# A change to a kernel

A Trainium2 kernel in Tile for eight cores. Each change is traced through the code before it is run; then its result is given, and at the end why.

## The inputs

From the reference program:

~~~python
D_MODEL = 1024
BATCH = 1
SEQ = 256
DEPTH = 1
DEC_BATCH = 1
DEC_SEQ = 2048
PAST_LEN = 512
GRID_W = 64
N_HEADS_GLA = 4
HEAD_DK = 128
HEAD_DV = 256
GLA_KDIM = N_HEADS_GLA * HEAD_DK
GLA_VDIM = N_HEADS_GLA * HEAD_DV
GATE_RANK = 16
GATE_NORM = 16.0
CHUNK = 64
N_FGROUPS = 4
FGROUP_CH = 128
FOURIER_DIM = N_FGROUPS * FGROUP_CH
ROPE_BASE = 10000.0
EPS = 1e-6
IN_DIM = 2 * GLA_KDIM + 2 * GLA_VDIM + 2 * GATE_RANK + 2 * FOURIER_DIM + 2 * D_MODEL
kernel_name = "hybrid_gla_fnet_diffusion_step"
_drawn_inputs = setup_float32
def setup_float32(seed: int = 0) -> dict:
    key = jax.random.key(0)
    ks = jax.random.split(key, 24)
    f32 = jnp.float32
    nrm = lambda k, shape, s: jax.random.normal(k, shape, f32) * s
    st_shape = (DEC_BATCH, DEPTH, N_HEADS_GLA, HEAD_DK, HEAD_DV)
    return {
        "x_prompt": nrm(ks[0], (BATCH, SEQ, D_MODEL), 1.0),
        "x_sample": nrm(ks[1], (DEC_BATCH, DEC_SEQ, D_MODEL), 1.0),
        "state_gla_fwd": nrm(ks[2], st_shape, 1.0),
        "state_gla_bwd": nrm(ks[3], st_shape, 1.0),
        "c": nrm(ks[4], (DEC_BATCH, D_MODEL), 1.0),
        "c_ctx": nrm(ks[5], (D_MODEL,), 1.0),
        "w_ada": nrm(ks[6], (DEPTH, D_MODEL, 3 * D_MODEL), 0.5 * D_MODEL ** -0.5),
        "b_ada": nrm(ks[7], (DEPTH, 3 * D_MODEL), 0.02),
        "norm_g": 1.0 + nrm(ks[8], (DEPTH, D_MODEL), 0.02),
        "w_in": nrm(ks[9], (DEPTH, D_MODEL, IN_DIM), D_MODEL ** -0.5),
        "w_alpha_fwd": nrm(ks[10], (DEPTH, GATE_RANK, GLA_KDIM), GATE_RANK ** -0.5),
        "b_alpha_fwd": nrm(ks[11], (DEPTH, GLA_KDIM), 0.02),
        "w_alpha_bwd": nrm(ks[12], (DEPTH, GATE_RANK, GLA_KDIM), GATE_RANK ** -0.5),
        "b_alpha_bwd": nrm(ks[13], (DEPTH, GLA_KDIM), 0.02),
        "gla_norm_g": 1.0 + nrm(ks[14], (DEPTH, HEAD_DV), 0.02),
        "w_four": nrm(ks[15], (DEPTH, N_FGROUPS, FGROUP_CH, FGROUP_CH), FGROUP_CH ** -0.5),
        "w_proj_a": nrm(ks[16], (DEPTH, GLA_VDIM, D_MODEL), GLA_VDIM ** -0.5),
        "w_proj_b": nrm(ks[17], (DEPTH, FOURIER_DIM, D_MODEL), FOURIER_DIM ** -0.5),
        "w_out": nrm(ks[18], (DEPTH, D_MODEL, D_MODEL), D_MODEL ** -0.5),
        "final_norm_g": 1.0 + nrm(ks[19], (D_MODEL,), 0.02),
    }
def setup_float32(seed=0):
    import zlib
    import numpy as np
    out = dict(_drawn_inputs(seed))
    spreads = {}
    factors = {'state_gla_fwd': 8.0,
     'state_gla_bwd': 8.0,
     'b_alpha_fwd': 5.591,
     'b_alpha_bwd': 5.597,
     'gla_norm_g': 8.0,
     'final_norm_g': 2.835}
    for name, (base, spread) in spreads.items():
        noise = np.random.default_rng([zlib.crc32(name.encode()), seed]).standard_normal(out[name].shape)
        drawn = base * np.exp(spread * noise) if base else spread * noise
        out[name] = __import__('jax').numpy.asarray(drawn.astype(out[name].dtype))
    for name, factor in factors.items():
        out[name] = (out[name] * factor).astype(out[name].dtype)
    return out
def setup_inputs():
    return {k: jnp.asarray(v).astype(jnp.bfloat16) for k, v in setup_float32(0).items()}
~~~

## The kernel

This version passes the check below. Parts that the changes do not touch are left out, as marked.

~~~python
import math
import ml_dtypes
import numpy as np
from concourse import bass, mybir
from concourse.libnrt import (
    PhysicalAddress,
    get_dma_mask_from_physical,
    logical_to_physical_core_id,
)
F32 = mybir.dt.float32
BF = mybir.dt.bfloat16
U16 = mybir.dt.uint16
ACT = mybir.ActivationFunctionType
ALU = mybir.AluOpType
POOL = mybir.EngineType.Pool
SP = mybir.EngineType.SP
PE = mybir.EngineType.PE
ACTE = mybir.EngineType.Activation
DVE = mybir.EngineType.DVE
EPS = 1e-6
D = 1024
NB = 9
NT = NB * 128
TT = 288
KC = 8
# ... lines 26 to 41 left out
def _bf(a):
    return np.ascontiguousarray(np.asarray(a, dtype=np.float64).astype(ml_dtypes.bfloat16))
# ... lines 44 to 60 left out
def _rope():
    n_freq = 32
    freqs = 10000.0 ** (-np.arange(n_freq) / n_freq)
    t = np.arange(2048)
    ang = np.stack([(t // 64)[:, None] * freqs, (t % 64)[:, None] * freqs], axis=1)
    c, s = np.cos(ang), np.sin(ang)
    cf = np.stack([c, c], axis=2).reshape(2048, 128)
    sf = np.stack([-s, s], axis=2).reshape(2048, 128)
    tab = np.stack([cf, sf], axis=1)
    return _bf(tab.reshape(2, 8, 128, 2, 128).transpose(0, 2, 1, 3, 4))
def _dft(n, half, cols):
    out = []
    for s in range(2):
        k = 2 * np.arange(cols) + s
        t = np.arange(half)
        ph = 2 * np.pi * ((t[:, None] * k[None, :]) % n) / n
        sc = 1.0 / math.sqrt(n * 128)
        out.append(np.stack([np.cos(ph) * sc, -np.sin(ph) * sc], axis=1))
    return np.stack(out)
def _peer(arm, rank):
    logical = arm.logical - arm.logical % 8 + rank
    phys = logical_to_physical_core_id(logical, arm.node_id_4, trn_type="TRN2")
    mask = get_dma_mask_from_physical(int(arm) % 128, phys)
    return PhysicalAddress.from_phys(phys, node_id=arm.node_id_4), mask
def _pair_masks(arm, me):
    out, used = {}, 0
    for dst in sorted(range(8), key=lambda r: (r // 4 == me // 4, r)):
        pa, m = _peer(arm, dst)
        e = [i for i in range(16) if (m & ~used) >> i & 1][:2]
        mk = sum(1 << i for i in e)
        used |= mk
        out[dst] = (pa, mk)
    return out
EVEN, ODD = [0, 2, 4, 6], [1, 3, 5, 7]
def kernel(tc, ins, outs):
# ... lines 96 to 118 left out
    with (
        tc.tile_pool(name="cst", bufs=1) as P,
        tc.tile_pool(name="big", bufs=5) as BIG,
        tc.tile_pool(name="rot", bufs=2) as R,
        tc.tile_pool(name="dr", bufs=1, space=bass.MemoryType.DRAM) as DR,
        tc.tile_pool(name="ps", bufs=7, space=bass.MemoryType.PSUM) as PS,
        tc.tile_pool(name="px", bufs=1, space=bass.MemoryType.PSUM) as PX,
    ):
        def ps(shape, dt=F32):
            return PS.tile(shape, dt, name="ps", tag="ps")
        def big(shape):
            return BIG.tile(shape, BF, name="big", tag="big")
        def ct(shape, dt, name, tag=None):
            return P.tile(shape, dt, name=name, tag=tag or name)
        def k1(shape, dt, name):
            return R.tile(shape, dt, name=name, tag="k1", bufs=8)
        def row(name):
            return R.tile([128, D], BF, name=name, tag="row", bufs=4)
# ... lines 137 to 139 left out
        xgp = ct([128, 4, KC, 32], BF, "xgp")
        up = ct([128, NT], BF, "up")
        rst = ct([128, 2, 256], BF, "rst")
        oA = [ct([128, 4, 2, 160], BF, "oA0"), ct([128, 4, 2, 128], BF, "oA1")]
        fA = ct([128, 4, 2, 128], BF, "fA")
        fAp = ct([128, 4, 2, 16], BF, "fAp")
        yd = DR.tile([8, 128, D], BF, name="yd")
        yw = [DR.tile([8, 64, D], BF, name=f"yw{i}") for i in range(2)]
        yp = DR.tile([8, 32, D], BF, name="yp")
        yst = DR.tile([8, 128, 256], BF, name="yst")
        with tc.collective(
            replica_groups=[list(range(8))],
            shared_outs=[
                allr[:], xg0[:], xg1[:], xgp[:], up[:], rst[:], oA[0][:], oA[1][:], fA[:], fAp[:],
                yd[:], yw[0][:], yw[1][:], yp[:], yst[:],
            ],
            sems=17,
        ) as cc, tc.manual_schedule(engines={PE, POOL, ACTE, DVE, SP}):
            (
                s_ada, s_x0, s_x1, s_xp, s_u, s_st, s_oa, s_ob, s_f, s_fp, s_y0, s_y1, s_y2, s_y3, s_ys, s_adl, s_xl,
            ) = cc.sems
            crow = ct([64, 128], BF, "crow")
            nc.vector.memset(crow[:], 0.0)
            cst = ct([128, 9 * 128 + 5], BF, "cst")
            xt = [ct([128, D], BF, f"xt{i}") for i in range(3)]
            w_ada = ct([128, KC, 384], BF, "w_ada")
            wa_src = ins["w_ada"][0].rearrange("(k p) n -> p k n", p=128)
            w1 = ct([128, KC, 544], BF, "w1")
            wu = ct([128, KC, 128], BF, "wu")
            wz = ct([128, 512], BF, "wz", "fst")
            nc.vector.memset(wz[:], 0.0)
            nc.sync.dma_start(out=crow[0:8, :], in_=ins["c"][0].rearrange("(k p) -> k p", p=128))
            nc.scalar.dma_start(out=crow[8:16, :], in_=ins["c_ctx"].rearrange("(k p) -> k p", p=128))
            nc.scalar.dma_start(out=cst[:, 0:128], in_=consts[:, 0:128])
            nc.sync.dma_start(out=xt[0][:], in_=ins["x_sample"][0, 0:128, :])
            nc.sync.dma_start(out=w_ada[:, 4:8, :], in_=wa_src[:, 4:8, :])
            nc.scalar.dma_start(out=w_ada[:, 0:4, :], in_=wa_src[:, 0:4, :])
# ... lines 177 to 204 left out
            def after(inst, dep):
                tc.add_manual_dep(
                    inst.ins if hasattr(inst, "ins") else inst,
                    (dep.ins if hasattr(dep, "ins") else dep).name,
                    mybir.DependencyInfo(mybir.DependencyClass.Sync, mybir.DependencyReason.DATA),
                    reason="order",
                )
# ... lines 212 to 215 left out
            nc.vector.memset(ln_scl[:], math.log(scl))
            def rsqrt(o, i, scale, np_=128, bias=0.0):
                nc.scalar.activation(o, i, ACT.Ln, bias=epst[0:np_, :], scale=scale)
                nc.scalar.activation(o, o, ACT.Exp, bias=bias, scale=-0.5)
            def warm(n):
                pw_ = ps([128, 512])
                for _ in range(n):
                    nc.tensor.matmul(pw_[:], wz[:, 0:128], wz[:], start=True, stop=True)
# ... lines 224 to 229 left out
            xs_ = [row("xs") for _ in range(3)]
            def xsq(b, np_):
                if b == 1:
                    nc.vector.scalar_tensor_tensor(
                        xs_[b][:], xt[b][:], 1.0, xt[b][:], ALU.mult, ALU.mult, accum_out=ss[:, b : b + 1]
                    )
                else:
                    nc.scalar.activation(
                        xs_[b][0:np_, :], xt[b][0:np_, :], ACT.Square, accum_out=ss[0:np_, b : b + 1]
                    )
            def xscale(b, np_):
                nc.vector.tensor_scalar(xs_[b][0:np_, :], xt[b][0:np_, :], rs[0:np_, b : b + 1], None, ALU.mult)
            def xtr(b, np_):
                pt = ps([128, KC, 128], BF)
                for k in range(KC):
                    nc.tensor.transpose(
                        pt[:, k, 0:np_], xs_[b][0:np_, k * 128 : (k + 1) * 128], ident[0:np_, 0:np_]
                    )
                return pt
            def xevac(b, pt, np_):
                a_ = nc.scalar.copy(xh[b][:, 0:4, :], pt[:, 0:4, 0:np_])
                v_ = nc.vector.tensor_copy(xh[b][:, 4:8, :], pt[:, 4:8, 0:np_])
                return a_, v_
# ... lines 253 to 306 left out
            gr = nc.vector.tensor_tensor(arow[:, 1, :], af[:], arow[:, 0, :], ALU.subtract)
            inc = cc.remote_dma_broadcast_einops(
                allr[:], arow[:], remote_sem=s_ada, repeat="R p h f -> S p R h f", local_sem=s_adl
            )
            cc.wait_inc(s_ada, inc, acquire=[allr[:]])
            xsq(1, 128)
            i_ = nc.sync.dma_start(out=w1[:, :, 0:256], in_=w_in[:, :, bass.ds(grp * 256 + 1024, 256)])
            after(i_, gr)
            nc.sync.dma_start(out=w1[:, :, 288:416], in_=w_in[:, :, bass.ds(grp * 128, 128)])
            w1_last = nc.sync.dma_start(out=w1[:, :, 416:544], in_=w_in[:, :, bass.ds(grp * 128 + 512, 128)])
            nc.sync.dma_start(out=rope[:], in_=rope_t[bass.ds(hs, 1)].rearrange("o p b c f -> p (o b) c f"))
            nc.sync.dma_start(out=wal[0:16, 0:128], in_=ins["w_alpha_fwd"][0])
            nc.sync.dma_start(out=wal[16:32, 128:256], in_=ins["w_alpha_bwd"][0])
            nc.sync.dma_start(out=wal[32:33, 0:128], in_=ins["b_alpha_fwd"][:, :])
            nc.sync.dma_start(out=wal[32:33, 128:256], in_=ins["b_alpha_bwd"][:, :])
            warm(5)
            rsqrt(rs[:, 1:2], ss[:, 1:2], 1.0 / D)
            xsq(2, 32)
            rsqrt(rs[0:32, 2:3], ss[0:32, 2:3], 1.0 / D, 32)
            xscale(1, 128)
            pt1 = xtr(1, 128)
            xscale(2, 32)
            ptp = xtr(2, 32)
            warm(4)
            p = ps([128, 16], BF)
            nc.tensor.transpose(p[:], crow[32:48, :], ident[32:48, 32:48])
            nrm = ct([128, 16], F32, "nrm")
            nc.vector.tensor_copy(nrm[:], p[:])
            pa_ = ps([128, 18, 2])
            for r in range(6):
                for h in range(2):
                    nc.tensor.matmul(
                        pa_[:, 3 * r : 3 * r + 3, :].rearrange("p j c -> p (j c)"), allr[:, r, h, :],
                        ident[0:6, 0:6], start=h == 0, stop=h == 1,
                    )
            sh = ct([128, KC, 2], F32, "sh")
            sca = ct([128, KC, 2], F32, "sca")
            nc.vector.scalar_tensor_tensor(
                sca[:], pa_[:, 8:16, :], 1.0,
                nrm[:, 0:8].rearrange("p (k o) -> p k o", o=1).broadcast_to([128, KC, 2]),
                ALU.add, ALU.mult,
            )
            nc.vector.tensor_copy(sh[:], pa_[:, 0:8, :])
            hT = ct([128, KC, NT], BF, "hT")
            hTt = ct([128, KC, TT], BF, "hTt")
            def aff(eng, o, i, k, cnd):
                return eng.tensor_scalar(
                    o, i, sca[:, k, cnd : cnd + 1], sh[:, k, cnd : cnd + 1], ALU.mult, ALU.add
                )
            cc.wait_inc(s_x0, 16, acquire=[xg0[:]])
            for k in range(KC):
                o_ = hT[:, k, 0:1024].rearrange("p (r i t) -> p r i t", r=4, i=2)[:, :, 0, :]
                if k in (2, 4, 7):
                    nc.scalar.activation(
                        o_, xg0[:, :, k, :], ACT.Identity, bias=sh[:, k, 0:1], scale=sca[:, k, 0:1]
                    )
                else:
                    aff(nc.vector, o_, xg0[:, :, k, :], k, 0)
            for i_ in xevac(1, pt1, 128):
                after(i_, w1_last)
            xevac(2, ptp, 32)
            send_x(1, xg1, s_x1)
            send_x(2, xgp, s_xp)
            cc.wait_inc(
                s_adl, nc.gpsimd.remote_dma_broadcast_local_sem_inc, acquire_for_writing=[arow[:]],
                block_collective=True,
            )
            cc.wait_inc(s_xl, 16, acquire_for_writing=[xh[0][:]], block_collective=True)
            v_ = ct([128, NB, 256], BF, "v")
            sga = ct([128, NB, 256], BF, "sga")
# ... lines 377 to 386 left out
            def bl(t, b0, n, st):
                return t[:, b0 : b0 + (n - 1) * st + 1 : st]
# ... lines 389 to 421 left out
            def gaunit(bs):
                pg = ps([128, 2, 256])
                for i, b in enumerate(bs):
                    for k in range(KC):
                        nc.tensor.matmul(
                            pg[:, i, :], hT[:, k, b * 128 : (b + 1) * 128], wga[:, k, :],
                            start=k == 0, stop=k == KC - 1,
                        )
                nc.scalar.activation(sga[:, bs[0] : bs[-1] + 1, :], pg[:, 0 : len(bs), :], ACT.Silu)
            def rtr(b):
                pr_ = ps([33, 128], BF)
                nc.tensor.transpose(pr_[:], rn_of[b][:], ident)
                nc.scalar.copy(rT[:, b, :], pr_[:])
            def gates(bs):
# ... lines 436 to 440 left out
                ab = R.tile([128, 2, 256], F32, name="gab")
# ... lines 442 to 448 left out
            def umat(bs):
                n = len(bs)
                st = bs[1] - bs[0] if n > 1 else 1
                pu = ps([128, 4, 128])
                for k in range(KC):
                    mv = bl(hT[:, k, :].rearrange("p (b t) -> p b t", b=NB), bs[0], n, st)
                    nc.tensor.matmul(pu[:, 0:n, :], wu[:, k, :], mv, start=k == 0, stop=k == KC - 1)
                nc.scalar.copy(bl(uo[:].rearrange("p (b t) -> p b t", b=NB), bs[0], n, st), pu[:, 0:n, :])
# ... lines 457 to 459 left out
            px_ = PX.tile([128, 37], F32, name="px")
# ... lines 461 to 493 left out
            AB = ua[:, NT : 3 * NT].rearrange("p (b c f) -> p b c f", b=NB, c=2)
            fS = ct([128, 1026], BF, "fS")
            fTp = ct([128, 8, 16], BF, "fTp")
            def abmat(b0, n):
                pab = ps([128, 2, 256])
                for i in range(n):
                    nc.tensor.matmul(
                        pab[:, i, :], um[:, (b0 + i) * 128 : (b0 + i + 1) * 128], csw[:], start=True, stop=True
                    )
                cp = nc.scalar.copy if n == 1 else nc.vector.tensor_copy
                cp(AB[:, b0 : b0 + n, :, :].rearrange("p b c f -> p b (c f)"), pab[:, 0:n, :])
# ... lines 505 to 524 left out
            main(2)
            cc.wait_inc(s_x1, 16, acquire=[xg1[:]])
            gx = ct([128, 1], BF, "gx")
            gate_x = nc.gpsimd.tensor_copy(gx[:], xg1[:, 0, 0, 0:1])
            for k in range(KC):
# ... lines 530 to 532 left out
                )
            def bulk(out, in_, gate=None):
                i_ = nc.sync.dma_start(out=out, in_=in_)
                if gate is not None:
                    after(i_, gate)
# ... lines 538 to 557 left out
            rtr(2)
            cc.wait_inc(s_xp, 16, acquire=[xgp[:]])
            for k in range(KC):
                aff(
# ... lines 562 to 581 left out
            pw = ps([128, 256])
            nc.tensor.matmul(pw[:, 0:128], Ccos, wfour[:], start=True, stop=True)
            nc.tensor.matmul(pw[:, 128:256], Csin, wfour[:], start=True, stop=True)
            nc.vector.tensor_copy(csw[:], pw[:])
            main(5)
            rtr(1)
            decays(EVEN)
            rtr(3)
            cc.wait_inc(s_u, 8, acquire=[up[:]])
            um_inst = nc.vector.scalar_tensor_tensor(um, uo[:], sgn, up[:], ALU.mult, ALU.add)
            wmg = []
            gate = um_inst
            for u in range(4):
                t = big([128, KC, 512])
                bulk(t[:], w_in[:, :, 4128 + 512 * u : 4128 + 512 * (u + 1)], gate)
                gate = None
                wmg.append(t)
            fgb = ct([128, D], BF, "fgb")
            bulk(fgb[:], ins["final_norm_g"].rearrange("(o d) -> o d", o=1).broadcast_to([128, D]))
            xw = ct([128, 2, 512], BF, "xw", "xt1")
            xm = ct([128, 1024], BF, "xm", "xt2")
            xq, fgq, fgw = xm[:, 0:256], xm[:, 256:512], xm[:, 512:1024]
            for c in range(4):
                cs_ = slice(256 * c, 256 * (c + 1))
                bulk(xq[32 * c : 32 * c + 32, :], ins["x_prompt"][0][:, cs_])
                bulk(
                    fgq[32 * c : 32 * c + 32, :],
                    ins["final_norm_g"][cs_].rearrange("(o d) -> o d", o=1).broadcast_to([32, 256]),
                )
            for c in range(2):
                cs_ = slice(512 * c, 512 * (c + 1))
                bulk(
                    xw[64 * c : 64 * c + 64, :, :],
                    ins["x_sample"][0, 128:256, cs_].rearrange("(w t) f -> t w f", w=2),
                )
                bulk(
                    fgw[64 * c : 64 * c + 64, :],
                    ins["final_norm_g"][cs_].rearrange("(o d) -> o d", o=1).broadcast_to([64, 512]),
                )
            wgb = big([128, KC, 512])
            bulk(wgb[:], w_in[:, :, 3616:4128])
            wpb = big([128, 4, D])
            bulk(wpb[:], ins["w_proj_b"][0].rearrange("(k p) n -> p k n", p=128))
            wpa, wo = [], []
            for lst, nm in ((wpa, "w_proj_a"), (wo, "w_out")):
                for u in range(2):
                    t = big([128, KC, 512])
                    bulk(t[:], ins[nm][0].rearrange("(k p) n -> p k n", p=128)[:, :, 512 * u : 512 * (u + 1)])
                    lst.append(t)
            main(7)
            rtr(5)
# ... lines 633 to 649 left out
            def dftblk(tb):
                mv = dftu[tb // 4][:, tb % 4]
                nc.tensor.matmul(pP[:], AB[:, tb, 0, :], mv[:, 0, :], start=tb == 0, stop=tb == 7)
                nc.tensor.matmul(pQ[:], AB[:, tb, 1, :], mv[:, 1, :], start=tb == 0, stop=tb == 7)
# ... lines 654 to 661 left out
            Qs = R.tile([128, 512], F32, name="Qs", tag="gab")
# ... lines 663 to 684 left out
            def dstates(d, pair):
                pd = ps([128, 2, 256])
                for i, n in enumerate(pair):
                    nc.tensor.matmul(pd[:, i, :], ke[d][:, n, :], v_[:, n, :], start=True, stop=True)
                    pds[d, n] = pd[:, i, :]
# ... lines 690 to 719 left out
            th = ct([128, 16, TT], BF, "th", "w1")
            def mgunit(obs, lo, n):
                pm = ps([128, len(obs), n])
                for i, ob in enumerate(obs):
                    for k in range(KC):
                        nc.tensor.matmul(
                            pm[:, i, :], wmg[ob // 4][:, k, (ob % 4) * 128 : (ob % 4 + 1) * 128],
                            hTt[:, k, lo : lo + n], start=k == 0, stop=k == KC - 1,
                        )
                nc.scalar.activation(th[:, obs[0] : obs[-1] + 1, lo : lo + n], pm[:], ACT.Tanh, scale=0.5)
            def gbunit(obs, lo, n):
                pm = ps([128, len(obs), n])
                for i, ob in enumerate(obs):
                    for k in range(KC):
                        nc.tensor.matmul(
                            pm[:, i, :], wgb[:, k, ob * 128 : (ob + 1) * 128], hTt[:, k, lo : lo + n],
                            start=k == 0, stop=k == KC - 1,
                        )
                nc.scalar.activation(gbs[:, obs[0] : obs[-1] + 1, lo : lo + n], pm[:], ACT.Silu)
            def grp(n_obs, m):
                return [list(range(i, min(i + m, n_obs))) for i in range(0, n_obs, m)]
# ... lines 741 to 757 left out
            for arm in tc.SwitchCoreId([POOL], n=256):
# ... lines 759 to 764 left out
                )
            cc.wait_inc(s_st, 8, acquire=[rst[:]])
            gaunit([8])
            for o in range(12):
# ... lines 769 to 786 left out
            for n in range(8):
                for d in range(2):
                    pos = n if d == 0 else 7 - n
                    if pos == 0:
                        nc.vector.tensor_scalar(Sb[:, n, d, :], Ini[:, d, :], ex[:, d, 0, 0:1], None, ALU.mult)
                    else:
                        nc.vector.scalar_tensor_tensor(
                            Sb[:, n, d, :], Ini[:, d, :], cdm[:, d, pos : pos + 1], Lm[:, n, d, :], ALU.mult, ALU.add
                        )
            for d in range(2):
                nc.vector.scalar_tensor_tensor(
                    fst[:, d, :], Inp[:, d, :], ex[:, d, 8, 1:2], pdS[:, d, :], ALU.mult, ALU.add
                )
            ssq = ct([128, NB], F32, "ssq")
            ro = ct([128, NB], F32, "ro")
            ogs = {}
            def outp(bs):
                n = len(bs)
                b0 = bs[0]
                po = ps([128, 2, 256])
                for i, b in enumerate(bs):
                    nc.tensor.matmul(po[:, i, :], sT[:, b, :], v_[:, b, :], start=True, stop=False)
                    nc.tensor.matmul(po[:, i, :], qd[0][:, b, :], Sb[:, b, 0, :], start=False, stop=False)
                    nc.tensor.matmul(po[:, i, :], qd[1][:, b, :], Sb[:, b, 1, :], start=False, stop=True)
                for i, b in enumerate(bs):
                    jk = k1([128, 256], BF, "jk")
                    nc.scalar.activation(jk[:], po[:, i, :], ACT.Square, accum_out=ssq[:, b : b + 1])
                rr = bl(ro, b0, n, 2)
                rsqrt(rr, bl(ssq, b0, n, 2), scl * scl / 256, bias=ln_scl[:])
                for i, b in enumerate(bs):
                    og = k1([128, 256], BF, "og")
                    nc.vector.scalar_tensor_tensor(
                        og[:], po[:, i, :], ro[:, b : b + 1], sga[:, b, :], ALU.mult, ALU.mult
                    )
                    ogs[b] = og
            def otr(bs):
                b0 = bs[0]
                pt = ps([128, 2, 2, 128], BF)
                for i, b in enumerate(bs):
                    for h in range(2):
                        nc.tensor.transpose(pt[:, i, h, :], ogs[b][:, h * 128 : (h + 1) * 128], ident)
                for h in range(2):
                    g_ = nrm[:, 8 + h : 9 + h]
                    if b0 < 8:
                        nc.vector.tensor_scalar(
                            oT[b0 % 2][:, b0 // 2 : b0 // 2 + 2, h, 0:128], pt[:, :, h, :], g_, None, ALU.mult
                        )
                    else:
                        nc.vector.tensor_scalar(
                            oT[0][:, :, h, 128:160], pt[:, 0, h, :].rearrange("p (d f) -> p d f", d=4),
                            g_, None, ALU.mult,
                        )
            def send_o(w, sem):
                for arm in tc.SwitchCoreId([POOL], n=256):
                    me = arm.logical % 8
                    tr = []
                    for d in range(4):
                        pa, m = _peer(arm, me // 4 * 4 + d)
                        tr.append(
                            bass.RemoteDMATransfer(
                                dma_engine_mask=0xF << (4 * d),
                                srcs=[oT[w][:, d].rearrange("p h t -> p (h t)")],
                                dsts=[
                                    bass.Dst(
                                        oA[w][:, me % 4].rearrange("p h t -> p (h t)"),
                                        rid=pa.rid, pnc=pa.pnc, write_sem=sem.sem,
                                    )
                                ],
                            )
                        )
                    cc.remote_dma_fused(tr)
                cc.wait_inc(sem, 16, acquire=[oA[w][:]])
            gbf = allr[:, 5:8, 0, :]
            gbc = ct([128, D], BF, "gbc")
            gbm = ct([128, 768], BF, "gbm")
            gbq, gbw = gbm[:, 0:256], gbm[:, 256:768]
            cc.wait_inc(s_fp, 16, acquire=[fAp[:]])
            cc.wait_inc(s_f, 16, acquire=[fA[:]])
            def fmul(c0, n, src):
                nc.vector.tensor_tensor(
                    fg[:, :, c0 : c0 + n].rearrange("p g (m s) -> p g s m", s=2), src,
                    gbs[:, :, c0 : c0 + n].rearrange("p g (m s) -> p g s m", s=2), ALU.mult,
                )
            def projb(obs, lo, n):
                pt = ps([128, len(obs), n])
                for i, ob in enumerate(obs):
                    for g in range(4):
                        nc.tensor.matmul(
                            pt[:, i, :], wpb[:, g, ob * 128 : (ob + 1) * 128], fg[:, g, lo : lo + n],
                            start=g == 0, stop=g == 3,
                        )
                a2 = a2s[:, obs[0] : obs[-1] + 1, lo : lo + n]
                nc.vector.scalar_tensor_tensor(
                    a2, th[:, 8 + obs[0] : 8 + obs[-1] + 1, lo : lo + n], 1.0, pt[:], ALU.add, ALU.mult
                )
                return a2
            def proja(obs, lo, n, a2):
                pt = ps([128, len(obs), n])
                for i, ob in enumerate(obs):
                    c0 = (ob % 4) * 128
                    for k in range(KC):
                        nc.tensor.matmul(
                            pt[:, i, :], wpa[ob // 4][:, k, c0 : c0 + 128], oA[0 if lo == 0 else 1][:, k // 2, k % 2, :],
                            start=k == 0, stop=k == KC - 1,
                        )
                a1 = k1([128, len(obs) * n], BF, "a1")
                a1 = a1[:].rearrange("p (o t) -> p o t", t=n)
                nc.vector.scalar_tensor_tensor(
                    a1, th[:, obs[0] : obs[-1] + 1, lo : lo + n], 1.0, pt[:], ALU.add, ALU.mult
                )
                nc.vector.tensor_tensor(mT[:, obs[0] : obs[-1] + 1, lo : lo + n], a1, a2, ALU.add)
            s2 = ct([128, 4], F32, "s2")
            r2 = ct([128, 4], F32, "r2")
            def store(parts, dst, sem, out):
                n = len(parts)
                t, f = dst.shape[1], D // n
                for arm in tc.SwitchCoreId([POOL], n=256):
                    me = arm.logical % 8
                    if me:
                        pa, m = _peer(arm, 0)
                        eng = [i for i in range(16) if m >> i & 1]
                        cc.remote_dma_fused(
                            [
                                bass.RemoteDMATransfer(
                                    dma_engine_mask=sum(1 << i for i in eng[c::n]), srcs=[parts[c]],
                                    dsts=[
                                        bass.Dst(
                                            dst[me, :, f * c : f * (c + 1)], rid=pa.rid, pnc=pa.pnc,
                                            write_sem=sem.sem,
                                        )
                                    ],
                                )
                                for c in range(n)
                            ]
                        )
                    else:
                        cc.wait_inc(sem, 3 * 16 + 4 * 8, acquire=[dst])
                for arm in tc.SwitchCoreId([SP], n=256):
                    if arm.logical % 8 == 0:
                        for c in range(n):
                            nc.sync.dma_start(out=out[0, :, f * c : f * (c + 1)], in_=parts[c])
                        nc.sync.dma_start(out=out[1:8], in_=dst[1:8])
            ysv = outs[1][0].rearrange("(r t) d -> r t d", r=8)
            def wave0():
                y0 = row("y0")
                yt = row("yt")
                for h in range(2):
                    pz = ps([128, 512])
                    for k in range(KC):
                        nc.tensor.matmul(
                            pz[:], mT[:, k, 0:128], wo[h][:, k, :], start=k == 0, stop=k == KC - 1
                        )
                    hh = slice(512 * h, 512 * (h + 1))
                    nc.vector.tensor_tensor(y0[:, hh], pz[:], gbc[:, hh], ALU.mult)
                    nc.vector.tensor_tensor(y0[:, hh], y0[:, hh], xt[0][:, hh], ALU.add)
                nc.scalar.activation(yt[:], y0[:], ACT.Square, accum_out=s2[:, 0:1])
                rsqrt(r2[:, 0:1], s2[:, 0:1], 1.0 / D)
                nc.vector.scalar_tensor_tensor(yt[:], y0[:], r2[:, 0:1], fgb[:], ALU.mult, ALU.mult)
                store([yt[:]], yd[:], s_y0, ysv[:, 0:128, :])
            def wavec(i, ng, lo, gbv, xv, fgv, dstage, sem, out, mid=None):
                m, n = 128 // ng, D // ng
                pz = ps([128, n])
                for k in range(KC):
                    for c in range(ng):
                        f0 = n * c
                        nc.tensor.matmul(
                            pz[m * c : m * c + m, :], mT[:, k, lo : lo + m],
                            wo[f0 // 512][:, k, f0 % 512 : f0 % 512 + n],
                            start=k == 0, stop=k == KC - 1,
                        )
                    if k == 6 and mid is not None:
                        mid()
                yq = k1([128, n], BF, "yq")
                jq = k1([128, n], BF, "jq")
                nc.vector.tensor_tensor(yq[:], pz[:], gbv, ALU.mult)
                nc.vector.tensor_tensor(yq[:], yq[:], xv, ALU.add)
                nc.scalar.activation(jq[:], yq[:], ACT.Square, accum_out=s2[:, i : i + 1])
                return yq, jq, i, ng, fgv, dstage, sem, out
            def wavef(yq, jq, i, ng, fgv, dstage, sem, out):
                m, n = 128 // ng, D // ng
                pf_ = ps([128, 1])
                nc.tensor.matmul(pf_[:], fold[:, 0 if ng == 4 else 1, :], s2[:, i : i + 1], start=True, stop=True)
                rsqrt(r2[:, i : i + 1], pf_[:], 1.0 / D)
                nc.vector.scalar_tensor_tensor(jq[:], yq[:], r2[:, i : i + 1], fgv, ALU.mult, ALU.mult)
                store([jq[m * c : m * c + m, :] for c in range(ng)], dstage[:], sem, out)
            def wave64(w, mid=None):
                lo = 128 + 64 * w
                return wavec(1 + w, 2, lo + 32, gbw, xw[:, w, :], fgw, yw[w], (s_y1, s_y2)[w], ysv[:, lo : lo + 64, :], mid)
            def wave_p():
                return wavec(3, 4, 128, gbq, xq, fgq, yp, s_y3, outs[0][0].rearrange("(r t) d -> r t d", r=8))
            GA = [[0, 1, 2], [3, 4, 5], [6, 7]]
            GB = [[0, 1, 2, 3], [4, 5, 6, 7]]
            def gate_rows():
                for h in range(2):
                    pgc = ps([128, 512])
                    for i in range(4):
                        ch = 16 + 4 * h + i
                        nc.tensor.matmul(
                            pgc[:, 128 * i : 128 * (i + 1)], selt[:, 2 * (ch % 3), :],
                            gbf[:, ch // 3 - 5, :], start=True, stop=True,
                        )
                    nc.scalar.mul(gbc[:, 512 * h : 512 * (h + 1)], pgc[:], 0.5)
                    nc.vector.tensor_scalar(
                        gbw[64 * h : 64 * h + 64, :], pgc[64 * h : 64 * h + 64, :], 0.5, None, ALU.mult
                    )
                pgq = ps([128, 256])
                for c in range(4):
                    for i in range(2):
                        ch = 16 + 2 * c + i
                        nc.tensor.matmul(
                            pgq[32 * c : 32 * c + 32, 128 * i : 128 * (i + 1)], selt[:, 2 * (ch % 3) + 1, 0:32],
                            gbf[:, ch // 3 - 5, :], start=True, stop=True,
                        )
                nc.scalar.mul(gbq, pgq[:], 0.5)
            NLE, SILU = "natural_log_exp_and_others", "silu_and_others"
            nc.scalar.preload_act_table_set(NLE)
            outp([8])
            outp([0, 2])
            outp([4, 6])
            mgunit([12], 0, TT)
            mgunit([13], 0, TT)
            mgunit([14], 0, TT)
            otr([8])
            otr([0, 2])
            otr([4, 6])
            send_o(0, s_oa)
            for arm in tc.SwitchCoreId([POOL], n=256):
                me = arm.logical % 8
                pa, m = _peer(arm, 0)
                cc.remote_dma(
                    yst[me], fst[:, 1, :] if me < 4 else fst[:, 0, :],
                    remote_sem=s_ys, pid=pa.pnc, routing_id=pa.rid, dma_engine_mask=m,
                )
                if me == 0:
                    cc.wait_inc(s_ys, 4 * 16 + 4 * 8, acquire=[yst[:]])
            for arm in tc.SwitchCoreId([SP], n=256):
                if arm.logical % 8 == 0:
                    nc.sync.dma_start(out=outs[2][0, 0].rearrange("h k v -> h k v"), in_=yst[4:8])
                    nc.sync.dma_start(out=outs[3][0, 0].rearrange("h k v -> h k v"), in_=yst[0:4])
            outp([1, 3])
            outp([5, 7])
            nc.scalar.preload_act_table_set(SILU)
            for o in range(4):
                gbunit([o], 0, TT)
            mgunit([15], 0, TT)
            gate_rows()
            otr([1, 3])
            otr([5, 7])
            send_o(1, s_ob)
            fmul(0, 128, fA[:, :, :, 0:64])
            fmul(128, 32, fAp[:])
            fmul(160, 128, fA[:, :, :, 64:128])
            nc.scalar.preload_act_table_set(NLE)
            for o in GA:
                a2 = projb(o, 0, 160)
                proja(o, 0, 160, a2)
            wave0()
            w_c = wave_p()
            b2b = [projb(o, 160, 128) for o in GB]
            for o, a2 in zip(GB, b2b):
                proja(o, 160, 128, a2)
                if o[0] == 0:
                    wavef(*w_c)
            w_a = wave64(0)
            w_b = wave64(1, lambda: wavef(*w_a))
            wavef(*w_b)
~~~

## The check

Each version is built for the chip and then run in the instruction-level simulator with its race detector on. The run must end, and the outputs must be finite and agree with the reference within bounds. A version can fail by a data race, a semaphore race, a deadlock, NaN or inf, wrong values, a read of memory that it has not written, or a refusal by the build. The simulator fills memory that was never written with NaN and refuses most reads of bytes that still belong to an earlier tile. Tile gives a tile its slot at its first write; tiles of one tag take their slots in the order in which the code first writes them, while other ready work may be reordered; a deadlock over slots is found when the kernel is built.

## Change 1, to the kernel above

~~~diff
--- before.py
+++ after.py
@@ -143,20 +143,19 @@
         oA = [ct([128, 4, 2, 160], BF, "oA0"), ct([128, 4, 2, 128], BF, "oA1")]
         fA = ct([128, 4, 2, 128], BF, "fA")
         fAp = ct([128, 4, 2, 16], BF, "fAp")
-        yd = DR.tile([8, 128, D], BF, name="yd")
-        yw = [DR.tile([8, 64, D], BF, name=f"yw{i}") for i in range(2)]
+        yw = [DR.tile([8, (64, 64, 64, 32, 32)[i], D], BF, name=f"yw{i}") for i in range(5)]
         yp = DR.tile([8, 32, D], BF, name="yp")
         yst = DR.tile([8, 128, 256], BF, name="yst")
         with tc.collective(
             replica_groups=[list(range(8))],
             shared_outs=[
                 allr[:], xg0[:], xg1[:], xgp[:], up[:], rst[:], oA[0][:], oA[1][:], fA[:], fAp[:],
-                yd[:], yw[0][:], yw[1][:], yp[:], yst[:],
+                *[y[:] for y in yw], yp[:], yst[:],
             ],
-            sems=17,
+            sems=20,
         ) as cc, tc.manual_schedule(engines={PE, POOL, ACTE, DVE, SP}):
             (
-                s_ada, s_x0, s_x1, s_xp, s_u, s_st, s_oa, s_ob, s_f, s_fp, s_y0, s_y1, s_y2, s_y3, s_ys, s_adl, s_xl,
+                s_ada, s_x0, s_x1, s_xp, s_u, s_st, s_oa, s_ob, s_f, s_fp, s_y0, s_y1, s_y2, s_y3, s_y4, s_y5, s_yl, s_ys, s_adl, s_xl,
             ) = cc.sems
             crow = ct([64, 128], BF, "crow")
             nc.vector.memset(crow[:], 0.0)
@@ -320,18 +319,13 @@
             nc.sync.dma_start(out=wal[32:33, 0:128], in_=ins["b_alpha_fwd"][:, :])
             nc.sync.dma_start(out=wal[32:33, 128:256], in_=ins["b_alpha_bwd"][:, :])
             warm(5)
-            rsqrt(rs[:, 1:2], ss[:, 1:2], 1.0 / D)
-            xsq(2, 32)
-            rsqrt(rs[0:32, 2:3], ss[0:32, 2:3], 1.0 / D, 32)
-            xscale(1, 128)
-            pt1 = xtr(1, 128)
-            xscale(2, 32)
-            ptp = xtr(2, 32)
-            warm(4)
             p = ps([128, 16], BF)
             nc.tensor.transpose(p[:], crow[32:48, :], ident[32:48, 32:48])
             nrm = ct([128, 16], F32, "nrm")
             nc.vector.tensor_copy(nrm[:], p[:])
+            rsqrt(rs[:, 1:2], ss[:, 1:2], 1.0 / D)
+            xscale(1, 128)
+            pt1 = xtr(1, 128)
             pa_ = ps([128, 18, 2])
             for r in range(6):
                 for h in range(2):
@@ -347,6 +341,10 @@
                 ALU.add, ALU.mult,
             )
             nc.vector.tensor_copy(sh[:], pa_[:, 0:8, :])
+            xsq(2, 32)
+            rsqrt(rs[0:32, 2:3], ss[0:32, 2:3], 1.0 / D, 32)
+            xscale(2, 32)
+            ptp = xtr(2, 32)
             hT = ct([128, KC, NT], BF, "hT")
             hTt = ct([128, KC, TT], BF, "hTt")
             def aff(eng, o, i, k, cnd):
@@ -596,10 +594,9 @@
                 bulk(t[:], w_in[:, :, 4128 + 512 * u : 4128 + 512 * (u + 1)], gate)
                 gate = None
                 wmg.append(t)
-            fgb = ct([128, D], BF, "fgb")
-            bulk(fgb[:], ins["final_norm_g"].rearrange("(o d) -> o d", o=1).broadcast_to([128, D]))
-            xw = ct([128, 2, 512], BF, "xw", "xt1")
+            xw = [ct([128, 2, 512], BF, "xw0", "xt0"), ct([128, 512], BF, "xw1")]
             xm = ct([128, 1024], BF, "xm", "xt2")
+            xr = ct([128, 2, 256], BF, "xr", "xt1")
             xq, fgq, fgw = xm[:, 0:256], xm[:, 256:512], xm[:, 512:1024]
             for c in range(4):
                 cs_ = slice(256 * c, 256 * (c + 1))
@@ -608,12 +605,17 @@
                     fgq[32 * c : 32 * c + 32, :],
                     ins["final_norm_g"][cs_].rearrange("(o d) -> o d", o=1).broadcast_to([32, 256]),
                 )
+                bulk(
+                    xr[32 * c : 32 * c + 32, :, :],
+                    ins["x_sample"][0, 192:256, cs_].rearrange("(w t) f -> t w f", w=2),
+                )
             for c in range(2):
                 cs_ = slice(512 * c, 512 * (c + 1))
                 bulk(
-                    xw[64 * c : 64 * c + 64, :, :],
-                    ins["x_sample"][0, 128:256, cs_].rearrange("(w t) f -> t w f", w=2),
-                )
+                    xw[0][64 * c : 64 * c + 64, :, :],
+                    ins["x_sample"][0, 0:128, cs_].rearrange("(w t) f -> t w f", w=2),
+                )
+                bulk(xw[1][64 * c : 64 * c + 64, :], ins["x_sample"][0, 128:192, cs_])
                 bulk(
                     fgw[64 * c : 64 * c + 64, :],
                     ins["final_norm_g"][cs_].rearrange("(o d) -> o d", o=1).broadcast_to([64, 512]),
@@ -800,6 +802,8 @@
             ssq = ct([128, NB], F32, "ssq")
             ro = ct([128, NB], F32, "ro")
             ogs = {}
+            jk = ct([128, 256], BF, "jk")
+            ogt = [ct([128, n, 256], BF, f"og{i}", f"xh{i}") for i, n in enumerate((4, 4, 1))]
             def outp(bs):
                 n = len(bs)
                 b0 = bs[0]
@@ -809,14 +813,13 @@
                     nc.tensor.matmul(po[:, i, :], qd[0][:, b, :], Sb[:, b, 0, :], start=False, stop=False)
                     nc.tensor.matmul(po[:, i, :], qd[1][:, b, :], Sb[:, b, 1, :], start=False, stop=True)
                 for i, b in enumerate(bs):
-                    jk = k1([128, 256], BF, "jk")
                     nc.scalar.activation(jk[:], po[:, i, :], ACT.Square, accum_out=ssq[:, b : b + 1])
                 rr = bl(ro, b0, n, 2)
                 rsqrt(rr, bl(ssq, b0, n, 2), scl * scl / 256, bias=ln_scl[:])
                 for i, b in enumerate(bs):
-                    og = k1([128, 256], BF, "og")
+                    og = ogt[b // 4][:, b % 4, :]
                     nc.vector.scalar_tensor_tensor(
-                        og[:], po[:, i, :], ro[:, b : b + 1], sga[:, b, :], ALU.mult, ALU.mult
+                        og, po[:, i, :], ro[:, b : b + 1], sga[:, b, :], ALU.mult, ALU.mult
                     )
                     ogs[b] = og
             def otr(bs):
@@ -857,9 +860,8 @@
                     cc.remote_dma_fused(tr)
                 cc.wait_inc(sem, 16, acquire=[oA[w][:]])
             gbf = allr[:, 5:8, 0, :]
-            gbc = ct([128, D], BF, "gbc")
-            gbm = ct([128, 768], BF, "gbm")
-            gbq, gbw = gbm[:, 0:256], gbm[:, 256:768]
+            gbm = ct([128, 1024], BF, "gbm")
+            gbq, gbw, gbr = gbm[:, 0:256], gbm[:, 256:768], gbm[:, 768:1024]
             cc.wait_inc(s_fp, 16, acquire=[fAp[:]])
             cc.wait_inc(s_f, 16, acquire=[fA[:]])
             def fmul(c0, n, src):
@@ -895,8 +897,9 @@
                     a1, th[:, obs[0] : obs[-1] + 1, lo : lo + n], 1.0, pt[:], ALU.add, ALU.mult
                 )
                 nc.vector.tensor_tensor(mT[:, obs[0] : obs[-1] + 1, lo : lo + n], a1, a2, ALU.add)
-            s2 = ct([128, 4], F32, "s2")
-            r2 = ct([128, 4], F32, "r2")
+            s2 = ct([128, 6], F32, "s2")
+            r2 = ct([128, 6], F32, "r2")
+            sent, srcs = {}, []
             def store(parts, dst, sem, out):
                 n = len(parts)
                 t, f = dst.shape[1], D // n
@@ -917,8 +920,11 @@
                                     ],
                                 )
                                 for c in range(n)
-                            ]
-                        )
+                            ],
+                            local_sem=s_yl,
+                        )
+                        sent[me] = sent.get(me, 0) + len(eng)
+                        srcs.extend(parts)
                     else:
                         cc.wait_inc(sem, 3 * 16 + 4 * 8, acquire=[dst])
                 for arm in tc.SwitchCoreId([SP], n=256):
@@ -927,22 +933,6 @@
                             nc.sync.dma_start(out=out[0, :, f * c : f * (c + 1)], in_=parts[c])
                         nc.sync.dma_start(out=out[1:8], in_=dst[1:8])
             ysv = outs[1][0].rearrange("(r t) d -> r t d", r=8)
-            def wave0():
-                y0 = row("y0")
-                yt = row("yt")
-                for h in range(2):
-                    pz = ps([128, 512])
-                    for k in range(KC):
-                        nc.tensor.matmul(
-                            pz[:], mT[:, k, 0:128], wo[h][:, k, :], start=k == 0, stop=k == KC - 1
-                        )
-                    hh = slice(512 * h, 512 * (h + 1))
-                    nc.vector.tensor_tensor(y0[:, hh], pz[:], gbc[:, hh], ALU.mult)
-                    nc.vector.tensor_tensor(y0[:, hh], y0[:, hh], xt[0][:, hh], ALU.add)
-                nc.scalar.activation(yt[:], y0[:], ACT.Square, accum_out=s2[:, 0:1])
-                rsqrt(r2[:, 0:1], s2[:, 0:1], 1.0 / D)
-                nc.vector.scalar_tensor_tensor(yt[:], y0[:], r2[:, 0:1], fgb[:], ALU.mult, ALU.mult)
-                store([yt[:]], yd[:], s_y0, ysv[:, 0:128, :])
             def wavec(i, ng, lo, gbv, xv, fgv, dstage, sem, out, mid=None):
                 m, n = 128 // ng, D // ng
                 pz = ps([128, n])
@@ -970,42 +960,51 @@
                 nc.vector.scalar_tensor_tensor(jq[:], yq[:], r2[:, i : i + 1], fgv, ALU.mult, ALU.mult)
                 store([jq[m * c : m * c + m, :] for c in range(ng)], dstage[:], sem, out)
             def wave64(w, mid=None):
-                lo = 128 + 64 * w
-                return wavec(1 + w, 2, lo + 32, gbw, xw[:, w, :], fgw, yw[w], (s_y1, s_y2)[w], ysv[:, lo : lo + 64, :], mid)
+                lo = (0, 64, 160)[w]
+                t0 = 64 * w
+                xv = xw[0][:, w, :] if w < 2 else xw[1][:]
+                return wavec(w, 2, lo, gbw, xv, fgw, yw[w], (s_y0, s_y1, s_y2)[w], ysv[:, t0 : t0 + 64, :], mid)
+            def wave32(w, mid=None):
+                t0 = 192 + 32 * w
+                return wavec(
+                    4 + w, 4, t0 + 32, gbr, xr[:, w, :], fgq, yw[3 + w], (s_y4, s_y5)[w], ysv[:, t0 : t0 + 32, :], mid
+                )
             def wave_p():
                 return wavec(3, 4, 128, gbq, xq, fgq, yp, s_y3, outs[0][0].rearrange("(r t) d -> r t d", r=8))
             GA = [[0, 1, 2], [3, 4, 5], [6, 7]]
             GB = [[0, 1, 2, 3], [4, 5, 6, 7]]
             def gate_rows():
-                for h in range(2):
-                    pgc = ps([128, 512])
+                pgw = ps([128, 512])
+                for c in range(2):
                     for i in range(4):
-                        ch = 16 + 4 * h + i
+                        ch = 16 + 4 * c + i
                         nc.tensor.matmul(
-                            pgc[:, 128 * i : 128 * (i + 1)], selt[:, 2 * (ch % 3), :],
+                            pgw[64 * c : 64 * c + 64, 128 * i : 128 * (i + 1)], selt[:, 2 * (ch % 3), 0:64],
                             gbf[:, ch // 3 - 5, :], start=True, stop=True,
                         )
-                    nc.scalar.mul(gbc[:, 512 * h : 512 * (h + 1)], pgc[:], 0.5)
-                    nc.vector.tensor_scalar(
-                        gbw[64 * h : 64 * h + 64, :], pgc[64 * h : 64 * h + 64, :], 0.5, None, ALU.mult
-                    )
-                pgq = ps([128, 256])
-                for c in range(4):
-                    for i in range(2):
-                        ch = 16 + 2 * c + i
-                        nc.tensor.matmul(
-                            pgq[32 * c : 32 * c + 32, 128 * i : 128 * (i + 1)], selt[:, 2 * (ch % 3) + 1, 0:32],
-                            gbf[:, ch // 3 - 5, :], start=True, stop=True,
-                        )
-                nc.scalar.mul(gbq, pgq[:], 0.5)
+                nc.scalar.mul(gbw, pgw[:], 0.5)
+                pgq = ps([128, 2, 256])
+                for cnd in range(2):
+                    for c in range(4):
+                        for i in range(2):
+                            ch = 16 + 2 * c + i
+                            nc.tensor.matmul(
+                                pgq[32 * c : 32 * c + 32, cnd, 128 * i : 128 * (i + 1)],
+                                selt[:, 2 * (ch % 3) + cnd, 0:32],
+                                gbf[:, ch // 3 - 5, :], start=True, stop=True,
+                            )
+                nc.scalar.mul(gbr, pgq[:, 0, :], 0.5)
+                nc.scalar.mul(gbq, pgq[:, 1, :], 0.5)
             NLE, SILU = "natural_log_exp_and_others", "silu_and_others"
             nc.scalar.preload_act_table_set(NLE)
             outp([8])
             outp([0, 2])
             outp([4, 6])
+            outp([1, 3])
+            outp([5, 7])
+            nc.scalar.preload_act_table_set(SILU)
             mgunit([12], 0, TT)
             mgunit([13], 0, TT)
-            mgunit([14], 0, TT)
             otr([8])
             otr([0, 2])
             otr([4, 6])
@@ -1023,16 +1022,14 @@
                 if arm.logical % 8 == 0:
                     nc.sync.dma_start(out=outs[2][0, 0].rearrange("h k v -> h k v"), in_=yst[4:8])
                     nc.sync.dma_start(out=outs[3][0, 0].rearrange("h k v -> h k v"), in_=yst[0:4])
-            outp([1, 3])
-            outp([5, 7])
-            nc.scalar.preload_act_table_set(SILU)
+            mgunit([14], 0, TT)
+            mgunit([15], 0, TT)
             for o in range(4):
                 gbunit([o], 0, TT)
-            mgunit([15], 0, TT)
-            gate_rows()
             otr([1, 3])
             otr([5, 7])
             send_o(1, s_ob)
+            gate_rows()
             fmul(0, 128, fA[:, :, :, 0:64])
             fmul(128, 32, fAp[:])
             fmul(160, 128, fA[:, :, :, 64:128])
@@ -1040,13 +1037,23 @@
             for o in GA:
                 a2 = projb(o, 0, 160)
                 proja(o, 0, 160, a2)
-            wave0()
+            w_0 = wave64(0)
+            w_1 = wave64(1)
             w_c = wave_p()
-            b2b = [projb(o, 160, 128) for o in GB]
+            wavef(*w_0)
+            b2b = [projb(GB[0], 160, 128)]
+            wavef(*w_1)
+            b2b.append(projb(GB[1], 160, 128))
             for o, a2 in zip(GB, b2b):
                 proja(o, 160, 128, a2)
                 if o[0] == 0:
                     wavef(*w_c)
-            w_a = wave64(0)
-            w_b = wave64(1, lambda: wavef(*w_a))
-            wavef(*w_b)
+            w_2 = wave64(2)
+            w_3 = wave32(0)
+            w_4 = wave32(1, lambda: wavef(*w_2))
+            wavef(*w_3)
+            wavef(*w_4)
+            for arm in tc.SwitchCoreId([POOL], n=256):
+                me = arm.logical % 8
+                if me:
+                    cc.wait_inc(s_yl, sent[me], acquire_for_writing=srcs, block_collective=True)
~~~

### Trace

1. Hunks in order.
 - `yd` goes. `yw` becomes five DRAM tiles of 64, 64, 64, 32 and 32 rows. `sems` goes 17 to 20.
 - The transpose of `crow` and `nrm` move up. `xsq(2)`, `xscale(2)` and `xtr(2)` move below `sh`, and `warm(4)` goes.
 - `fgb` goes. `xw` becomes `xw0` (tag `xt0`) and `xw1`; `xr` takes tag `xt1`.
 - `jk` becomes one tile, and `og` moves from `k1` to `ogt` on tags `xh0`, `xh1`, `xh2`.
 - `gbc` goes; `gbm` grows to 1024 columns with `gbr`. `s2` and `r2` get six columns.
 - `store` gains `local_sem=s_yl`, `sent` and `srcs`. `wave0` goes, and three `wave64` and two `wave32` stand in.
 - `gate_rows` is rebuilt. `outp`, `mgunit` and `gate_rows` calls are reordered. A final Pool wait on `s_yl` is added.

2. Semaphore names. `s_ada` to `s_fp` are 10, `s_y0` to `s_y5` make 16, and `s_yl, s_ys, s_adl, s_xl` make 20. This equals `sems=20`. The shared list names all five `yw`, so every remote destination is shared.

3. Early reorder. Could a cycle arise between PE, DVE and ACT? DVE order is `nrm`, `xscale(1)`, `sca`, `sh`, `xscale(2)`. PE order is `p`, `xtr(1)`, `pa_`, `xtr(2)`. `pa_` needs only `allr`; `xtr(2)` needs `xscale(2)`, after `sh`, which needs `pa_`. ACT does the rsqrt for column 1, then `xsq(2)`, then the rsqrt for column 2. No edge points back. `ptp` is written before `xevac(2, ptp, 32)`. At most `p`, `pt1`, `pa_` and `ptp` are new live banks here.

4. Space. `fgb` and `gbc` free 4096 bytes per partition. `gbm` adds 512, `xw1` 1024 and `jk` 512. `ogt` needs 2048, 2048 and 512 bytes. `xevac` writes `xh[b]` as eight rows of 128 or 32 bf16, which gives exactly 2048 and 512. The sum shrinks if the slots are shared.

5. Residual tiles. Is `xt[0]` still read after `xw0` takes its slot? The printed late reader was `wave0`, which is gone; `xscale` reads it early. `xw[0]` gets tokens 0..127 as `[64, 2, 512]` for each half; w=1 holds 64..127. `xw[1]` gets 128..191. `xr` gets 192..255 as `[32, 2, 256]` per column group. All 128 partitions are written in each.

6. Wave indices. `mT` holds tokens 0..127 in columns 0..127, the prompt in 128..159, and tokens 128..255 in 160..287.
 - `wave64(0)`: lo 0, t0 0. `wave64(1)`: lo 64, t0 64. `wave64(2)`: lo 160, t0 128.
 - `wave32(0)`: t0 192, lo 224. `wave32(1)`: t0 224, lo 256, ending at 288, equal to `TT`.
 - `s2` columns are 0, 1, 2, 4, 5, and 3 for the prompt. The `fold` index follows `ng`, and `fgq` is laid out in four groups, as `wave32` needs.
 Output rows 0..255 are each written once per rank. Waves 0 and 1 follow all of `GA`, so their `mT` columns are complete.

7. `gate_rows`. `pgw[64*c:64*c+64, ...]` takes 64 stationary columns and starts at 0 or 64. `pgq` is 2*256*4 = 2048 bytes, one bank. A `start=True` matmul clears bits over its bank and quadrants, and the Trainium skill (PSUM) says the data stays. Every product is one complete matmul, so no partial sum is lost. `cnd` 0 selects the sample row, as the old `2 * (ch % 3)` did, and `gbr` reads it. `allr` is unaltered between.

8. Output heads. For b=8, `ogt[2][:, 0, :]` is in range; b=0..7 map to `ogt[0]` and `ogt[1]`. `jk` is written by ACT alone and never read. Five `outp` calls precede the first `otr`; each `po` is released after its DVE reads. The og data stay in separate columns, so nothing is overwritten. `preload_act_table_set(SILU)` now precedes `mgunit([12])`; the Tanh of `mgunit([15])` stood under that set before.

9. `k1` slots. Could the final wait on `srcs` hold too many of the eight? The final wait names each `jq`, so a `jq` lives to the end.
 - First trips: three `a1` are dead after `GA`. After `w_c`, live tiles are three `yq` and three `jq`, six.
 - `wavef(*w_0)` and `wavef(*w_1)` free two `yq`. The two `GB` `a1` fit, and `wavef(*w_c)` frees the third `yq`.
 - `w_2` makes three old `jq` plus `yq2`, `jq2`: five. `w_3` makes seven.
 - Last: inside `wave32(1, ...)` the `mid` at k=6 runs `wavef(*w_2)` before `yq` is written, freeing `yq2`: six. Then `yq4` and `jq4` make eight.
 A free-pool allocation fits exactly eight. Moving `jk` and `og` off the tag does not leave them holding slots.

10. `s_yl`. Each nonzero rank has six stores, each adding `len(eng)`. The receive count of 3*16 + 4*8 says 16 or 8 engines, and `eng[c::n]` partitions them for n of 2 or 4, none empty. The total is 96 or 48. The single wait is for the total of all increments, so no subset can satisfy it. Rank 0 sends nothing and skips it. Each `s_y` receives one store per sender and is awaited at 80 on rank 0 before SP reads `dst`.

11. `xh` slots. Are the remote reads of `xh[1]` and `xh[2]` finished when `og` is written over them? The printed wait is `cc.wait_inc(s_xl, 16, acquire_for_writing=[xh[0][:]]...)`, naming only `xh[0]`. `send_x` is partly left out, so whether its later sends have a tracked completion is unseen. The peers' receive waits lie far earlier in time, but no printed edge takes their completion to the DVE write on this core. This stays open as a possible race, not a shown one.

12. PSUM at the tail. `w_0`, `w_1` and `w_c` each use one `pz`, freed by the first DVE multiply. `pf_` comes inside `mid` while the last `pz` is open; it is a different bank of seven. No PE wait depends on a later PE instruction: `wavef(*w_2)` needs the ACT Square of wave 2, issued earlier.

13. Weighing. Values, indices, semaphore totals, banks and the `k1` count close. The riskiest new access is the `og` write into the `xh1` and `xh2` slots. Only the `xh0` part is closed by a printed line, the `s_xl` wait. The next risk is the exactly full `k1` tag, closed by `mid()` standing before the `yq` of the last wave. The forecast is a pass by a narrow margin, with a data race on `xh[1]` as the main alternative.

Verdict before the run: it passes the check (chance of passing: 57 in 100).

### Result

The version deadlocked.

~~~text
concourse.bass_interp.DeadlockException: Deadlock detected!
 Core 4 deadlocked waiting for Sem97 (barrier_Pool_Activation_PE_DVE_SP_release), sem=0 is_ge 1 in instruction I-22492
 Core 4 deadlocked waiting for Sem97 (barrier_Pool_Activation_PE_DVE_SP_release), sem=0 is_ge 1 in instruction I-22490
~~~

## Trying a fix

The printed lines, likely only the first of the message, show engines of core 4 at an all-engine barrier whose release stays 0; the instruction that holds it back is not named. The final wait on `s_yl` can. `SwitchCoreId([POOL], n=256)` traces one body per possible core, and `_peer` shows that `arm.logical` passes 7. `sent[me]`, keyed by `arm.logical % 8`, therefore adds the engines of every arm with that remainder. With 256 arms each key sums 32 arms: 32 * 96 = 3072, or 32 * 48 = 1536 where eight engines send. One core runs one arm, so its six stores likely add 96 or 48, and Pool never passes the wait. A repair must count per arm. `int(arm)`, which `_peer` already uses, separates all of them. No other printed counter accumulates over arms.

~~~diff
--- before.py
+++ after.py
@@ -924,5 +924,5 @@
                             local_sem=s_yl,
                         )
-                        sent[me] = sent.get(me, 0) + len(eng)
+                        sent[int(arm)] = sent.get(int(arm), 0) + len(eng)
                         srcs.extend(parts)
                     else:
@@ -1057,3 +1057,3 @@
                 me = arm.logical % 8
                 if me:
-                    cc.wait_inc(s_yl, sent[me], acquire_for_writing=srcs, block_collective=True)
+                    cc.wait_inc(s_yl, sent[int(arm)], acquire_for_writing=srcs, block_collective=True)
~~~

Each arm now waits for the engines of its own six stores, 96 or 48, which one core can supply. No tile, slot or send changes. Two risks remain: a fused send may add another amount than `len(eng)` to its local semaphore, and the `og` writes over `xh1` and `xh2` may race with sends in left-out lines. The failed run got far without a report of the latter, so a pass is likelier than not. Chance of passing: 74 in 100.

The patched version passed the check.

The messages name only a barrier. That the wait on `s_yl` held it back rests on the pass, since only the key of `sent` differs. The pass confirms that the count keyed by `int(arm)` can be met, and that nothing else in change 1 fails the check; the patched version was not run on a chip. The patch cures the fault and gives up no overlap and no part of the change: the final wait still holds for all six stores. The amounts 96 and 48 rested on the masks that `_peer` returns, which the try marked as likely. `srcs` still collects the same parts once per arm, which is harmless repetition.

## Why change 1 failed

The deciding rule is that the count a core waits for on the `local_sem` of its own sends must not exceed what the one arm it executes in each switch produces. A count below that amount would not hang, but the wait would then not cover all six stores. It comes from the code and from what `wait_inc` does: with `block_collective=True` it is a real wait on Pool, which ends only when the semaphore has gained the announced count. Before the change the stores had no `local_sem` and no such wait, and the printed counts inside switches were constants. A chip would hang too (not run): the Trainium skill's page on hangs names unsatisfiable semaphore waits as a cause.

The trace in hindsight. Step 10 went wrong. It said "The total is 96 or 48" and that "The single wait is for the total of all increments". Those are the increments that arrive. The operand `sent[me]` was never evaluated; one arm per `me` was assumed. `n=256` beside `% 8` stood in the same function, and `_peer` uses `arm.logical - arm.logical % 8`, which makes sense only when several groups of eight are traced. Running the loop by hand for logical 4 and then 12 would have shown `sent[4]` grow twice within one `store`.

Step 13 repeated the error by closing "semaphore totals".

Step 9's slot count is not contradicted, since the patched version keeps those allocations. Step 11's open question about `xh[1]` and `xh[2]` applies unchanged to the patched version, whose run reported no race there. That settles nothing about the chip.

To carry over. When a Python dictionary or list is updated inside a per-core switch, multiply by the number of arms that share the key, and compare the resulting wait with the increments of the single arm a core executes.
